# A change to a kernel

A Trainium2 kernel in Tile. Each change is traced through the code before it is run; then its result is given, and at the end why.

## The inputs

From the reference program:

~~~python
D_MODEL = 1024
BATCH = 1
SEQ = 256
DEPTH = 4
N_MIXERS = 4
N_HEADS = 8
HEAD_DIM = D_MODEL // N_HEADS
D_FF = 4 * D_MODEL
ROPE_THETA = 10000.0
NORM_EPS = 1e-6
NEG_INF = -1e30
NSA_KV_GROUPS = 2
NSA_HEADS_PER_GROUP = N_HEADS // NSA_KV_GROUPS
NSA_CMP_BLOCK = 32
NSA_CMP_STRIDE = 16
NSA_SEL_BLOCK = 64
NSA_SEL_TOPK = 16
NSA_WINDOW = 512
NSA_QBLOCK = 64
NSA_FORCE_BONUS = 1000.0
NSA_IN_DIM = N_HEADS * HEAD_DIM + 6 * NSA_KV_GROUPS * HEAD_DIM + 3 * N_HEADS
SB_QBLOCK = 128
CONV_WIDTH = 31
MOBA_BLOCK = 256
MOBA_TOPK = 3
MOBA_QBLOCK = 32
N_NSA = (DEPTH + 3) // 4
N_SB = (DEPTH + 2) // 4
N_CONV = (DEPTH + 1) // 4
N_MOBA = DEPTH // 4
kernel_name = 'hybrid_nsa_stickbreak_conformer_moba_trunk'
_drawn_inputs = setup_inputs
def setup_inputs(seed: int = 0) -> dict:
    key = jax.random.key(seed)
    keys = iter(jax.random.split(key, 32))
    def w(shape, fan_in):
        return jax.random.normal(next(keys), shape, jnp.float32) * (fan_in ** -0.5)
    def gain(shape):
        return 1.0 + 0.05 * jax.random.normal(next(keys), shape, jnp.float32)
    def small(shape, s):
        return s * jax.random.normal(next(keys), shape, jnp.float32)
    D, DH, L = D_MODEL, HEAD_DIM, NSA_CMP_BLOCK
    return {
        'x': jax.random.normal(next(keys), (BATCH, SEQ, D), jnp.float32),
        'attn_norm': gain((DEPTH, D)),
        'mlp_norm': gain((DEPTH, D)),
        'mlp_w_up': w((DEPTH, D, D_FF), D),
        'mlp_w_down': w((DEPTH, D_FF, D), D_FF),
        'nsa_w_in': w((N_NSA, D, NSA_IN_DIM), D),
        'nsa_q_norm': gain((N_NSA, DH)),
        'nsa_k_norm': gain((N_NSA, 3, DH)),
        'nsa_cmp_pos': small((N_NSA, 2, L, DH), 0.1),
        'nsa_w_cmp': w((N_NSA, 2, L, DH, DH), L * DH),
        'nsa_w_out': w((N_NSA, N_HEADS * DH, D), N_HEADS * DH),
        'sb_w_in': w((N_SB, D, 3 * N_HEADS * DH), D),
        'sb_w_out': w((N_SB, N_HEADS * DH, D), N_HEADS * DH),
        'conv_w_in': w((N_CONV, D, 2 * D), D),
        'conv_dw_w': w((N_CONV, CONV_WIDTH, D), CONV_WIDTH),
        'conv_dw_b': small((N_CONV, D), 0.02),
        'conv_ln_g': gain((N_CONV, D)),
        'conv_ln_b': small((N_CONV, D), 0.02),
        'conv_w_out': w((N_CONV, D, D), D),
        'moba_w_in': w((N_MOBA, D, 3 * N_HEADS * DH), D),
        'moba_q_norm': gain((N_MOBA, DH)),
        'moba_k_norm': gain((N_MOBA, DH)),
        'moba_w_out': w((N_MOBA, N_HEADS * DH, D), N_HEADS * DH),
    }
def setup_inputs(seed=0):
    import zlib
    import numpy as np
    out = dict(_drawn_inputs(seed))
    spreads = {}
    factors = {'nsa_q_norm': 3.948,
     'nsa_k_norm': 4.259,
     'conv_dw_b': 4.145,
     'conv_ln_g': 3.298,
     'conv_ln_b': 8.0,
     'moba_q_norm': 8.0,
     'moba_k_norm': 8.0}
    for name, (base, spread) in spreads.items():
        noise = np.random.default_rng([zlib.crc32(name.encode()), seed]).standard_normal(out[name].shape)
        drawn = base * np.exp(spread * noise) if base else spread * noise
        out[name] = __import__('jax').numpy.asarray(drawn.astype(out[name].dtype))
    for name, factor in factors.items():
        out[name] = (out[name] * factor).astype(out[name].dtype)
    return out
~~~

## The kernel

This version passes the check below. Parts that the changes do not touch are left out, as marked.

~~~python
import math
from contextlib import ExitStack
import numpy as np
import concourse.bass as bass
import concourse.tile as tile
from concourse import mybir
from concourse._compat import with_exitstack
F32 = mybir.dt.float32
F32R = mybir.dt.float32r
AF = mybir.ActivationFunctionType
ALU = mybir.AluOpType
AX = mybir.AxisListType
P = 128
S = 256
D = 1024
NT = S // P
KT = D // P
DFF = 4096
NH = 8
DH = 128
EPS = 1e-6
SCALE = DH ** -0.5
NEG = -1e30
CW = 31
NEG_SUM = -1e20
CU = 288
SUMS = ((0, 1, 2, 3), (4, 5), (6, 7))
CONV_PLAN = (
    (("stack", 0),),
# ... lines 30 to 43 stand in the diff
    [("kc", 0), ("kc", 1), ("vc", 0), ("vc", 1)],
    [("ks", 0), ("ks", 1), ("kw", 0), ("kw", 1)],
    [("q", 0), ("q", 1), ("q", 2), ("q", 3)],
    [("vs", 0), ("vw", 0), ("gates", 0)],
    [("vs", 1), ("vw", 1), ("q", 4)],
    [("q", 5), ("q", 6), ("q", 7)],
)
NSA_BASE = {"q": 0, "kc": 1024, "vc": 1280, "ks": 1536, "vs": 1792, "kw": 2048, "vw": 2304, "gates": 2560}
class Norm:
    pass
@with_exitstack
def trunk(ctx: ExitStack, tc: tile.TileContext, A: dict, out: bass.AP):
    nc = tc.nc
    const = ctx.enter_context(tc.tile_pool(name="const", bufs=1))
    rawp = ctx.enter_context(tc.tile_pool(name="rawp", bufs=3))
    hlp = ctx.enter_context(tc.tile_pool(name="hlp", bufs=8))
    act = ctx.enter_context(tc.tile_pool(name="act", bufs=2))
    sm = ctx.enter_context(tc.tile_pool(name="sm", bufs=4))
    ps = ctx.enter_context(tc.tile_pool(name="ps", bufs=2, space=bass.MemoryType.PSUM))
    def bank(tag, name):
        return ps.tile([P, 512], F32, tag=tag, bufs=4 if tag == "B" else 2, name=name)
    def start_norm(i):
        n = Norm()
        n.g = gains[:, i]
# ... lines 68 to 70 left out
    def split(hi, lo, src):
        a = nc.scalar.copy(hi, src)
        return a, nc.vector.tensor_sub(lo, src, hi.bitcast(F32))
    def prep(n, m):
# ... lines 75 to 77 left out
        nc.vector.scalar_tensor_tensor(lo, xr[:, m], n.g[:, m:m + 1], hi.bitcast(F32), op0=ALU.mult, op1=ALU.subtract)
# ... lines 79 to 84 left out
    def token_stats(n, tag):
        o = bank(tag, "ms")
# ... lines 87 to 92 left out
    def finish(m, o, n, scale=None):
        if scale is not None:
# ... lines 95 to 102 left out
        return [r[:, t:t + 1] for t in range(NT)]
    def broadcast_rows(dst, cols, tag):
        o = bank(tag, "bc")
        for t in range(NT):
            nc.tensor.matmul(o[:, t * P:(t + 1) * P], lhsT=cols[t].to_broadcast([P, P]), rhs=ident, start=t == 0,
                             stop=t == NT - 1, skip_group_check=True)
        if dst is None:
            return o
        nc.scalar.copy(dst, o[:, :S])
    def piece(src, n, parts, before=None):
        raw = rawp.tile([P, 2048], F32, tag="raw", name="raw")
        w = n // parts
        if before is None:
# ... lines 116 to 134 stand in the diff
                    views.append((wh[:, k * width:(k + 1) * width], wl[:, k * width:(k + 1) * width]))
        return views
    def mm3(o, aT, kt, t, w, first, last):
        wh, wl = w
# ... lines 139 to 147 stand in the diff
    def proj_T(aT, v, fs):
        os_ = [bank("B", "projT") for f in fs]
        for kt in range(KT):
            for o, f in zip(os_, fs):
                c = slice(f * P, (f + 1) * P)
                nc.tensor.matmul(o, lhsT=v[kt][0][:, c], rhs=aT[:, kt], start=kt == 0, stop=False)
                nc.tensor.matmul(o[:, :S], lhsT=v[kt][1][:, c], rhs=aT[:, kt, 0], start=False, stop=kt == KT - 1)
        return os_
    def mm3_T(o, w, aT, kt, first, last):
        wh, wl = w
        nc.tensor.matmul(o, lhsT=wh, rhs=aT[:, kt, 0], start=first, stop=False, skip_group_check=True)
        nc.tensor.matmul(o, lhsT=wh, rhs=aT[:, kt, 1], start=False, stop=False, skip_group_check=True)
        nc.tensor.matmul(o, lhsT=wl, rhs=aT[:, kt, 0], start=False, stop=last, skip_group_check=True)
    class Acc:
        def __init__(self):
            self.b = {}
        def add(self, m, w, aT, kt, first, last):
            if m // 2 not in self.b:
                self.b[m // 2] = bank("AC"[m // 4], f"acc{m // 2}")
            fs = slice(m * P, (m + 1) * P)
            mm3_T(self.tile(m), (w[0][:, fs], w[1][:, fs]), aT, kt, first and m % 2 == 0, last)
        def tile(self, m):
            return self.b[m // 2][:, (m % 2) * S:(m % 2 + 1) * S]
    class Out:
        def __init__(self, aT, w, n, early=4):
            self.aT, self.n = aT, n
            self.w, self.src = [], w
# ... lines 175 to 177 left out
        def load(self, parts):
            for i in parts:
                self.w += piece(self.src[:, i * 2048:(i + 1) * 2048], 2048, 2)
        def go(self, kts, ms):
            last = KT - 1 in kts
            pairs = [(m, kt) for m in ms for kt in kts] if last else [(m, kt) for kt in kts for m in ms]
            for m, kt in pairs:
                self.acc.add(m, self.w[kt], self.aT, kt, kt == 0, kt == KT - 1)
                if kt == KT - 1:
                    finish(m, self.acc.tile(m), self.n)
    def mlp(i, n, nxt_i, side=None):
        with tc.tile_pool(name=f"mlp{i}", bufs=2) as mp:
# ... lines 190 to 192 left out
            final = nxt_i is None
            nxt = None if final else start_norm(nxt_i)
            if final:
                rows = {}
                xs = [mp.tile([P, D], F32, tag=f"xs{t}", bufs=1, name=f"xs{t}") for t in range(NT)]
                rinv = sm.tile([P, NT], F32, tag="rinv", name="rinv")
            else:
                rinv = mp.tile([P, S], F32, tag="rinv", bufs=1, name="rinv")
            def stats():
                if final:
                    token_stats(n, "B")
                    nc.vector.reciprocal(rinv, n.me)
                    for t in range(NT):
                        for c in range(2):
                            pt = bank("B", "xt")
                            for k in range(4):
                                nc.tensor.transpose(pt[:, k * P:(k + 1) * P], xr[:, 4 * c + k, t * P:(t + 1) * P],
                                                    ident)
                            nc.scalar.copy(xs[t][:, c * 512:(c + 1) * 512], pt)
                else:
                    o = bank("B", "ms")
# ... lines 214 to 216 left out
            def up(j):
                v = col_chunk(A[f"up{i}"], j * 4096, 512)
                s = mp.tile([P, 4, S], F32, tag="s", name="s")
                os_ = []
                for f in range(4):
# ... lines 222 to 225 left out
                    nc.scalar.copy(b, o[:, S:])
                    nc.vector.tensor_add(s[:, f], o[:, :S], b)
                q = mp.tile([P, 4, S], F32, tag="q", name="q")
                nc.vector.scalar_tensor_tensor(q, s, 0.0, s, op0=ALU.max, op1=ALU.mult)
# ... lines 230 to 233 left out
            def down(j):
                w = []
                for h in range(2):
                    w += piece(A[f"down{i}"][:, (2 * j + h) * 2048:(2 * j + h + 1) * 2048], 2048, 2)
                u = uTs.pop(j)
                if final:
                    for h in range(2):
                        sl = slice(h * 512, (h + 1) * 512)
                        for t in range(NT):
                            if j == 0:
                                rows[t, h] = bank("AC"[h], f"dn{t}{h}")
# ... lines 245 to 247 left out
                            if j == 7:
                                nc.vector.scalar_tensor_tensor(xs[t][:, sl], rows[t, h], rinv[:, t:t + 1], xs[t][:, sl],
                                                               op0=ALU.mult, op1=ALU.add)
                                nc.sync.dma_start(out[t * P:(t + 1) * P, sl], xs[t][:, sl])
                    return
                pairs = [(m, k) for m in range(KT) for k in range(4)] if j == 7 else \
                    [(m, k) for k in range(4) for m in range(KT)]
                for m, k in pairs:
                    acc.add(m, w[k], u, k, j == 0 and k == 0, j == 7 and k == 3)
                    if j == 7 and k == 3:
                        finish(m, acc.tile(m), nxt, rinv)
            for j in range(9):
                if j < 8:
                    up(j)
                if j == 1:
                    stats()
                if j >= 1:
                    down(j - 1)
# ... lines 266 to 272 stand in the diff
            nc.sync.dma_start(g[:, i], bass.AP(tensor=a.tensor, offset=a.offset, ap=[[0, P], [DH, n], [1, DH]]))
        cs = st[:, 1024:].rearrange("p (t q i d) -> p t q i d", t=NT, q=2, i=2)
# ... lines 275 to 282 stand in the diff
    def head_scale(pool, v, nh, me, dst):
        sq = pool.tile([P, 4, DH], F32, tag="t2", bufs=3, name="sq")
        nc.scalar.activation(sq[:, :nh], v, AF.Square)
        ss = sm.tile([P, 4], F32, tag="ss", name="ss")
        nc.vector.tensor_reduce(ss[:, :nh], sq[:, :nh], axis=AX.X, op=ALU.add)
# ... lines 288 to 294 stand in the diff
            nc.vector.tensor_tensor(m1[:, :nh], v, g1, op=ALU.mult)
            nc.vector.tensor_tensor(m2[:, :nh].rearrange("p h (a b) -> p h a b", b=64), swapped(src, nh),
                                    g2.rearrange("p h (a b) -> p h a b", b=64), op=ALU.mult)
        else:
            for i in range(2):
                h2 = slice(2 * i, 2 * i + 2)
                nc.vector.tensor_tensor(m1[:, h2], v[:, h2], g1[i], op=ALU.mult)
                nc.vector.tensor_tensor(m2[:, h2].rearrange("p h (a b) -> p h a b", b=64),
                                        swapped(src[:, 2 * i * DH:], 2),
                                        g2[i].rearrange("p h (a b) -> p h a b", b=64), op=ALU.mult)
        nc.vector.tensor_add(m1[:, :nh], m1[:, :nh], m2[:, :nh])
        return m1
    def normed(pool, src, nh, me):
        rs = sm.tile([P, 4], F32, tag="rs4", name="rs4")
        v = src.rearrange("p (h d) -> p h d", d=DH)
        head_scale(pool, v, nh, me, rs[:, :nh])
        qn = pool.tile([P, 4 * DH], F32, tag="t2", bufs=3, name="qn")
        nc.vector.tensor_tensor(qn[:, :nh * DH].rearrange("p (h d) -> p h d", d=DH), v,
                                rs[:, :nh, None].to_broadcast([P, nh, DH]), op=ALU.mult)
        return qn[:, :nh * DH]
    def head_eps(n):
        got = []
        for t in range(NT):
            e = sm.tile([P, 1], F32, tag="heps", name="heps")
            nc.vector.tensor_scalar(e, n.me[:, t:t + 1], DH * EPS, None, op0=ALU.mult)
            got.append(e)
        return got
    def nsa(n, first):
        aT = n.xT
        nxt = start_norm(4)
        with tc.tile_pool(name="nsa", bufs=1) as sp:
            G = sp.tile([P, NT, 2, 4, DH], F32, name="G")
# ... lines 327 to 336 left out
            vcmp = sp.tile([32, DH], F32, name="vcmp")
            nc.vector.memset(kcat[:, :, 256:288], 0.0)
            nc.vector.memset(vcmp, 0.0)
            oT = act.tile([P, KT, 2, NT, P], F32R, tag="aT", name="oT")
            with tc.tile_pool(name="nsw", bufs=2) as wp:
                he, rx, nrx = [], [], []
                def stats():
                    token_stats(n, "B")
                    he.extend(head_eps(n))
                    rx.extend(rstd(n))
                    for t in range(NT):
                        r_ = sm.tile([P, 1], F32, tag="nrx", name="nrx")
# ... lines 349 to 359 stand in the diff
                    nc.vector.tensor_scalar(nrq[:, t, h0:h0 + nh], rq[:, t, h0:h0 + nh], -1.0, None, op0=ALU.mult)
                    r = rope(wp, src, nh, G[:, t, 0, 0:1].to_broadcast([P, nh, DH]),
# ... lines 362 to 376 stand in the diff
                        ts_ = slice(t * P, (t + 1) * P)
                        if not he:
                            stats()
                        if ci == 0:
                            kn = normed(wp, o[:, :256], 2, he[t])
                            r = rope(wp, kn, 2, G[:, t, 0, 1:2].to_broadcast([P, 2, DH]),
                                     G[:, t, 1, 1:2].to_broadcast([P, 2, DH]))
                            vc = wp.tile([P, 2, DH], F32, tag="vc", name="vc")
                            nc.scalar.mul(vc, o[:, 256:].rearrange("p (a b) -> p a b", b=P), rx[t])
                            transpose_to([(kcT[:, 0, :, ts_], (0, 2)), (kcT[:, 1, :, ts_], (2, 4))],
                                         [r[:, 0], r[:, 1], vc[:, 0], vc[:, 1]])
                        elif ci == 1:
                            kn = normed(wp, o, 4, he[t])
                            g1, g2 = ([G[:, t, i, 2 + k:3 + k].to_broadcast([P, 2, DH]) for k in range(2)]
                                      for i in range(2))
                            r = rope(wp, kn, 4, g1, g2, True)
# ... lines 393 to 395 left out
                        elif ci == 2:
                            queries(t, o, 0, 4)
                        elif ci == 5:
                            queries(t, o[:, :384], 5, 3)
                        else:
                            g = ci - 3
                            nc.scalar.mul(vv[:, t, :, g], o[:, :256].rearrange("p (a b) -> p a b", b=P), rx[t])
                            if ci == 3:
                                gt = wp.tile([P, 24], F32, tag="gt", name="gt")
                                nc.scalar.activation(gt, o[:, 256:280], AF.Exp, scale=nrx[t])
                                nc.vector.tensor_scalar(gt, gt, 1.0, None, op0=ALU.add)
                                nc.vector.reciprocal(gates[:, t].rearrange("p a b -> p (a b)"), gt)
                            else:
                                queries(t, o[:, 256:384], 4, 1)
# ... lines 410 to 415 stand in the diff
                        win = wp.tile([P, 960], F32, tag="win", bufs=1, name="win").rearrange(
                            "p (l g n) -> p l g n", g=2, n=15)
                        kc = kcT[:, kv]
                        for g in range(2):
                            src = bass.AP(tensor=kc.tensor, offset=kc.offset + g * S,
                                          ap=[kc.ap[0], [1, 32], [16, 15]])
                            nc.vector.tensor_tensor(win[:, :, g], src,
                                                    posT[:, kv, :, None].to_broadcast([P, 32, 15]), op=ALU.add)
                        pc = bank("B", "pc")
                        for hf in range(2):
                            raw = rawp.tile([P, 2048], F32, tag="raw", name="rawc")
                            nc.sync.dma_start(raw, A["nsa_cmp"][:, kv, hf * 2048:(hf + 1) * 2048])
                            for l in range(16):
                                ll = hf * 16 + l
# ... lines 430 to 435 stand in the diff
                            nc.tensor.transpose(pt[:, :30], kk[:30], ident[:30, :30])
                            for g in range(2):
                                nc.scalar.copy(kcat[:, g, 256:286], pt[:, :30])
                        else:
                            nc.scalar.copy(vcmp[:30], pc[:30, :DH])
                def scores(h, t):
                    g = h // 4
                    w = (1 + t) * P
                    q = qT[:, h, t * P:(t + 1) * P]
                    r_, nr = rq[:, t, h:h + 1], nrq[:, t, h:h + 1]
                    mx = sm.tile([P, 3], F32, tag="mx", name="mx")
                    if t == 0:
                        s0 = bank("B", "sc")
                        nc.tensor.matmul(s0[:, 256:288], lhsT=identr, rhs=mk[:, P + 32 * g:][:, :32],
                                         start=True, stop=False, skip_group_check=True)
                        nc.tensor.matmul(s0[:, :256], lhsT=identr, rhs=diag2, start=False, stop=False,
# ... lines 452 to 456 left out
                        views = [s0[:, :P], s0[:, P:256], s0[:, 256:288]]
                    else:
                        kb = kcat[:, g]
                        views = []
                        for br in range(2):
                            s0 = bank("B", f"sc{br}")
                            nc.tensor.matmul(s0[:, P:256], lhsT=identr, rhs=mk[:, :P], start=True, stop=False,
                                             skip_group_check=True)
                            if br == 0:
                                nc.tensor.matmul(s0[:, 256:288], lhsT=identr, rhs=mk[:, P + 64 + 32 * g:][:, :32],
# ... lines 467 to 475 left out
                            views.append(s0[:, :256])
                        views.append(cmp_view)
                    nc.vector.tensor_reduce(mx[:, 2:3], views[2], axis=AX.X, op=ALU.max)
                    nm = sm.tile([P, 3], F32, tag="nm", name="nm")
                    nc.vector.tensor_scalar(nm, mx, NEG_SUM, nr, op0=ALU.max, op1=ALU.mult)
                    pr = wp.tile([P, 544], F32, tag="pr", bufs=4, name="pr")
                    sums = sm.tile([P, 3], F32, tag="sums", name="sums")
                    for br, (a, b) in enumerate(((0, w), (w, 2 * w), (2 * w, 2 * w + 32))):
                        nc.scalar.activation(pr[:, a:b], views[br], AF.Exp, bias=nm[:, br:br + 1], scale=r_,
                                             accum_out=sums[:, br:br + 1])
                    co = sm.tile([P, 3], F32, tag="co", name="co")
                    nc.vector.tensor_scalar(co, sums, 1e-30, None, op0=ALU.max)
# ... lines 488 to 490 left out
                    nc.vector.tensor_tensor(v, v, co[:, 0:2, None].to_broadcast([P, 2, w]), op=ALU.mult)
                    nc.vector.tensor_scalar(pr[:, 2 * w:2 * w + 32], pr[:, 2 * w:2 * w + 32], co[:, 2:3], None,
                                            op0=ALU.mult)
                    return pr
                def mix(h, t, pr):
                    g = h // 4
                    nb = 1 + t
                    w = nb * P
                    pp = bank("C", "pp")
                    for i in range(2 * nb):
                        nc.tensor.transpose(pp[:, i * P:(i + 1) * P], pr[:, i * P:(i + 1) * P], ident)
                    PT = wp.tile([P, 4, P], F32, tag="PT", bufs=3, name="PT")
                    nc.scalar.copy(PT[:, :2 * nb], pp[:, :2 * w].rearrange("p (a b) -> p a b", b=P))
                    po = bank("C", "po")
                    nc.tensor.transpose(po[:32, :P], pr[:, 2 * w:2 * w + 32], ident)
                    PTc = wp.tile([32, P], F32, tag="PTc", bufs=3, name="PTc")
                    nc.scalar.copy(PTc, po[:32, :P])
                    ov = po[:, P:256]
                    for k in range(2 * nb):
# ... lines 510 to 524 stand in the diff
                tables()
                chunk(1)
                chunk(2)
                chunk(3)
                compress()
# ... lines 530 to 536 stand in the diff
                o.go(range(4), range(4, 8))
                o.go(range(4, 8), range(4, 8))
        return nxt
    def stick(n):
        aT = n.xT
        nxt = start_norm(5)
        with tc.tile_pool(name="sb", bufs=1) as sp, tc.tile_pool(name="sbw", bufs=2) as wp:
            mkr = sp.tile([P, 384], F32R, name="mkr")
            tri = sp.tile([P, 2, P], F32, name="tri")
            st = wp.tile([P, 384], F32, tag="e", bufs=3, name="st")
            nc.sync.dma_start(st, A["sb_mask"])
            nc.vector.tensor_copy(mkr, st)
            nc.sync.dma_start(tri, A["sb_tri"])
# ... lines 550 to 554 left out
            def stats():
                token_stats(n, "C")
                rx.extend(rstd(n))
                broadcast_rows(rbc, rx, "C")
            oT = act.tile([P, KT, 2, NT, P], F32R, tag="aT", name="oT")
            def heads_T(col, dst, h0, scale):
                v = col_chunk(A["sb_w"], col * 4096, 512)
                os_ = []
                for f in range(4):
# ... lines 564 to 569 left out
                    nc.scalar.copy(b, o[:, S:])
                    nc.vector.tensor_add(b, o[:, :S], b)
                    nc.vector.scalar_tensor_tensor(dst[:, h0 + f], b, scale, rbc, op0=ALU.mult, op1=ALU.mult)
            def values(col, hf):
                v = col_chunk(A["sb_w"], col * 4096, 512)
# ... lines 575 to 577 left out
            def weights(h):
                z = bank("B", "z")[:, :384]
                nc.tensor.matmul(z, lhsT=identr, rhs=mkr, start=True, stop=False, skip_group_check=True)
# ... lines 581 to 584 left out
                e = wp.tile([P, 384], F32, tag="e", bufs=3, name="e")
# ... lines 586 to 588 left out
                s_ = wp.tile([P, 384], F32, tag="sp", bufs=3, name="sp_")
                nc.vector.scalar_tensor_tensor(s_, z, 0.0, e, op0=ALU.max, op1=ALU.add)
                nc.tensor.matmul(z[:, :S], lhsT=tri[:, 0], rhs=s_[:, :S], start=False, stop=False,
                                 skip_group_check=True)
                nc.tensor.matmul(z[:, P:S], lhsT=tri[:, 1], rhs=s_[:, S:], start=False, stop=False,
                                 skip_group_check=True)
                nc.tensor.matmul(z[:, S:], lhsT=tri[:, 0], rhs=s_[:, S:], start=False, stop=True,
                                 skip_group_check=True)
                a = wp.tile([P, 384], F32, tag="a", bufs=4, name="a")
                nc.scalar.activation(a, z, AF.Exp)
                return a
            def mix(h, a):
                ov = bank("B", "ov")
# ... lines 602 to 612 left out
            o = Out(oT, A["sb_wo"], nxt)
            o.go(range(4), range(8))
            o.go(range(4, 8), range(8))
        return nxt
    def taps_tile(ch):
        w = tapp.tile([P, 4, 2, P], F32, tag=f"taps{ch}", name=f"taps{ch}")
        nc.vector.tensor_tensor(w.rearrange("p g m (c q) -> p (g m c) q", q=32),
                                eye[:, None, :].to_broadcast([P, 32, 32]),
                                tp[:, ch, :, None].to_broadcast([P, 32, 32]), op=ALU.mult)
        taps[ch] = w
    def conv(n):
        aT = n.xT
        nxt = start_norm(6)
        with tc.tile_pool(name="cv", bufs=1) as sp, tc.tile_pool(name="cvw", bufs=2) as wp, \
                tc.tile_pool(name="cvd", bufs=2, space=bass.MemoryType.DRAM) as dp:
            cw = sp.tile([P, KT, 3], F32, name="cw")
            nc.sync.dma_start(cw, A["conv_small"])
# ... lines 630 to 636 left out
            def stack(ch):
                dr = dp.tile([P, CU], F32, tag="dr", name="dr")
                nc.sync.dma_start(dr, up[:, ch])
# ... lines 640 to 643 left out
                ust[ch] = st
            def on_pe(ch):
                st = ust.pop(ch)
                for g in range(4):
                    o = bank("B", "cv")
                    for m in range(2):
                        nc.tensor.matmul(o[:, :S + 12], lhsT=taps[ch][:, g, m], rhs=st[:, g * CU + 16 * m:g * CU + 16 * m + S + 12],
                                         start=m == 0, stop=m == 1)
                    gs = slice(32 * g, 32 * g + 32)
                    nc.scalar.activation(ac[gs, ch], o[gs, 4 * g:4 * g + S], AF.Identity, bias=cw[gs, ch, 0:1])
                    for c in range(4):
                        if c != g:
                            nc.vector.tensor_tensor(ac[gs, ch], o[32 * c:32 * c + 32, 4 * c:4 * c + S], ac[gs, ch],
# ... lines 657 to 661 left out
            def sums(i):
                chs = SUMS[i]
                w = len(chs) * P
                pts = [bank("AC"[t], "uT") for t in range(NT)]
                for k, ch in enumerate(chs):
                    for t in range(NT):
                        nc.tensor.transpose(pts[t][:, k * P:(k + 1) * P], ac[:, ch, t * P:(t + 1) * P], ident)
# ... lines 669 to 675 left out
                if i == 0:
                    total(1)
                    nc.vector.tensor_scalar(nc_, su[:, :, 0], -1.0 / w, None, op0=ALU.mult)
                square(1)
                if i > 0:
                    total(1)
                square(0)
            outs = []
            def start_out(_):
                outs.append(Out(oT, A["conv_wo"], nxt, EARLY))
            def run(work):
                for kind, what in work:
                    {"stack": stack, "pe": on_pe, "sums": sums, "out": start_out}[kind](what)
            ahead = [col_chunk(A["conv_w"], 0, 512)]
            for c in range(4):
                v = ahead.pop(0)
# ... lines 692 to 697 stand in the diff
                        for kt in range(KT):
                            for m, (wi, xi) in enumerate(((0, 0), (0, 1), (1, 0))):
# ... lines 700 to 706 stand in the diff
                    ab = wp.tile([P, 2, S], F32, tag="ab", name="ab")
                    nc.vector.tensor_tensor(ab, o.rearrange("p (a b) -> p a b", a=2),
                                            rbc[:, None, :].to_broadcast([P, 2, S]), op=ALU.mult)
                    nc.scalar.activation(ab[:, 1], ab[:, 1], AF.Sigmoid)
                    nc.vector.tensor_mul(up[:, ch, CW - 1:CW - 1 + S], ab[:, 0], ab[:, 1])
                    run(CONV_PLAN[ch])
            mr = sm.tile([P, 2, NT], F32, tag="mr", name="mr")
            pre = sm.tile([P, 3, NT], F32, tag="lnp", name="lnp")
            ve = sm.tile([P, NT], F32, tag="ve", name="ve")
            d_ = sm.tile([P, NT], F32, tag="dm", name="dm")
            g = groups - 1
            for k, a in enumerate((su, s2)):
                nc.vector.tensor_reduce(pre[:, k], a[:, :, :g], axis=AX.X, op=ALU.add)
                nc.vector.tensor_scalar(pre[:, k], pre[:, k], 1.0 / D, None, op0=ALU.mult)
            nc.vector.tensor_add(pre[:, 2], pre[:, 0], nc_)
            nc.vector.scalar_tensor_tensor(d_, su[:, :, g], 1.0 / D, pre[:, 2], op0=ALU.mult, op1=ALU.add)
            nc.vector.scalar_tensor_tensor(mr[:, 0], su[:, :, g], 1.0 / D, pre[:, 0], op0=ALU.mult, op1=ALU.add)
            nc.vector.scalar_tensor_tensor(d_, d_, -1.0, d_, op0=ALU.mult, op1=ALU.mult)
            nc.vector.tensor_add(d_, d_, pre[:, 1])
            nc.vector.scalar_tensor_tensor(ve, s2[:, :, g], 1.0 / D, d_, op0=ALU.mult, op1=ALU.add)
            nc.vector.tensor_scalar(ve, ve, 0.0, EPS, op0=ALU.max, op1=ALU.add)
            nc.gpsimd.tensor_tensor(mr[:, 1], ve, nhalf[:, :NT], op=ALU.pow)
            rb = [broadcast_rows(None, [mr[:, i, t:t + 1] for t in range(NT)], "B") for i in range(2)]
            o = outs[0]
            for c0, w in STEPS:
                h = slice(c0, c0 + w)
                for k, op in enumerate((ALU.subtract, ALU.mult)):
                    nc.vector.tensor_tensor(ac[:, h], ac[:, h], rb[k][:, None, :S].to_broadcast([P, w, S]), op=op)
                for ch in range(c0, c0 + w):
                    nc.scalar.activation(ac[:, ch], ac[:, ch], AF.Silu, scale=cw[:, ch, 1:2], bias=cw[:, ch, 2:3])
# ... lines 737 to 740 left out
            o.go(range(4), range(8))
            o.go(range(4, 8), range(8))
        return nxt
    def moba(n):
        aT = n.xT
        nxt = start_norm(7)
        with tc.tile_pool(name="mb", bufs=1) as sp:
            G = sp.tile([P, NT, 2, 2, DH], F32, name="G")
            qT = sp.tile([P, NH, S], F32, name="qT")
            kT = sp.tile([P, NH, S], F32, name="kT")
            vv = sp.tile([P, NT, D], F32, name="vv")
            mkr = sp.tile([P, P], F32R, name="mkr")
            rq = sp.tile([P, NT, NH], F32, name="rq")
            oT = act.tile([P, KT, 2, NT, P], F32R, tag="aT", name="oT")
            with tc.tile_pool(name="mbw", bufs=2) as wp:
                st = wp.tile([P, 384], F32, tag="p2", bufs=4, name="st")
                he, rx = [], []
                def stats():
                    token_stats(n, "B")
                    he.extend(head_eps(n))
                    rx.extend(rstd(n))
# ... lines 762 to 768 stand in the diff
                    for t in range(NT):
                        o = os_[t]
                        if not he:
                            stats()
                        if ty == 1:
                            src = normed(wp, o, 4, he[t])
                        else:
                            src = o
# ... lines 777 to 786 stand in the diff
                    for t in range(NT):
                        nc.scalar.mul(vv[:, t, hf * 512:(hf + 1) * 512], os_[t], rx[t])
                def weights(h):
                    sc = bank("B", "sc")
                    nc.tensor.matmul(sc[:, P:384], lhsT=identr, rhs=mkr[:, None, :].to_broadcast([P, 2, P]), start=True,
                                     stop=False, skip_group_check=True)
                    nc.tensor.matmul(sc[:, :S], lhsT=qT[:, h, P:], rhs=kT[:, h], start=False, stop=False,
                                     skip_group_check=True)
                    nc.tensor.matmul(sc[:, S:384], lhsT=qT[:, h, :P], rhs=kT[:, h, :P], start=False, stop=True,
                                     skip_group_check=True)
                    nm = sm.tile([P, 2], F32, tag="nm", name="nm")
                    parts = ((1, slice(0, S)), (0, slice(S, 384)))
                    for t, sl in parts:
                        nc.vector.tensor_reduce(nm[:, t:t + 1], sc[:, sl], axis=AX.X, op=ALU.max)
                    nc.vector.scalar_tensor_tensor(nm, nm, -1.0, rq[:, :, h], op0=ALU.mult, op1=ALU.mult)
                    p = wp.tile([P, 384], F32, tag="p2", bufs=4, name="p")
                    sums = sm.tile([P, 2], F32, tag="sums", name="sums")
                    for t, sl in parts:
                        nc.scalar.activation(p[:, sl], sc[:, sl], AF.Exp, bias=nm[:, t:t + 1], scale=rq[:, t, h:h + 1],
                                             accum_out=sums[:, t:t + 1])
                    nc.vector.reciprocal(sums, sums)
                    for t, sl in parts:
                        nc.vector.tensor_scalar(p[:, sl], p[:, sl], sums[:, t:t + 1], None, op0=ALU.mult)
                    pp = bank("B", "pp")
                    for i, c in enumerate((S, 0, P)):
                        nc.tensor.transpose(pp[:, i * P:(i + 1) * P], p[:, c:c + P], ident)
                    pT = wp.tile([P, 384], F32, tag="pT", bufs=4, name="pT")
                    nc.scalar.copy(pT, pp[:, :384])
                    return pT
                def mix(h, pT):
                    ov = bank("B", "ov")
                    hs = slice(h * DH, (h + 1) * DH)
                    nc.tensor.matmul(ov[:, :S], lhsT=vv[:, 0, hs], rhs=pT[:, :S], start=True, stop=False)
                    nc.tensor.matmul(ov[:, P:S], lhsT=vv[:, 1, hs], rhs=pT[:, S:], start=False, stop=True)
                    split(oT[:, h, 0], oT[:, h, 1], ov[:, :S].rearrange("p (t c) -> p t c", c=P))
# ... lines 822 to 827 stand in the diff
                        mix(4 * hf + h, pT[h])
                o = Out(oT, A["moba_wo"], nxt)
                o.go(range(4), range(8))
                o.go(range(4, 8), range(8))
        return nxt
    xr = const.tile([P, KT, S], F32, name="xr")
    gains = const.tile([P, 8, KT], F32, name="gains")
    ident = const.tile([P, P], F32, name="ident")
    nc.scalar.dma_start(gains, A["norms"])
    nc.scalar.dma_start(ident, A["ident"])
    nhalf = const.tile([P, 4], F32, name="nhalf")
    nc.vector.memset(nhalf, -0.5)
# ... lines 840 to 842 left out
    feats = list(range(0, KT, 2))
    def load_x():
        m = feats.pop(0)
        nc.sync.dma_start(xr[:, m:m + 2], A["x"][:, m:m + 2])
        for i in range(2):
            prep(n, m + i)
    identr = const.tile([P, P], F32R, name="identr")
# ... lines 850 to 853 left out
    with tc.tile_pool(name="taps", bufs=1) as tapp:
        tp = tapp.tile([P, KT, 32], F32, name="tp")
        nc.sync.dma_start(tp, A["conv_taps"])
        eye = tapp.tile([P, 32], F32, name="eye")
        nc.sync.dma_start(eye, A["eye32"])
# ... lines 859 to 863 left out
def _chunks(w, cols):
    out = []
    for c in cols:
        a = np.concatenate([w[:, i:j] for i, j in c], axis=1)
        out.append(a.reshape(KT, P, -1).transpose(1, 0, 2).reshape(P, -1))
    return np.ascontiguousarray(np.concatenate(out, axis=1))
def _even(n, width=512):
    return [[(i, i + width)] for i in range(0, n, width)]
def _constants():
    half = DH // 2
    inv = (np.float32(10000.0) ** (-np.arange(half, dtype=np.float32) / np.float32(half))).astype(np.float32)
# ... lines 875 to 877 left out
    tab = np.stack([np.concatenate([c, c], 1) * r, np.concatenate([-s, s], 1) * r], 1)
    tab = np.stack([tab * SCALE, tab], 1)
    rope = np.ascontiguousarray(tab.reshape(NT, P, 2, 2, DH).transpose(1, 0, 2, 3, 4)).astype(np.float32)
# ... lines 881 to 885 left out
    for t in range(NT):
        for g in range(2):
# ... lines 888 to 890 left out
            mask.append(m)
# ... lines 892 to 894 left out
    tri = np.stack([np.where(i[:, None] >= i[None, :], -1.0, 0.0), np.full((P, P), -1.0)], 1).astype(np.float32)
    return {
        "ident": np.eye(P, dtype=np.float32), "rope": rope, "causal": causal,
        "nsa_mask": np.ascontiguousarray(mask.astype(np.float32)), "sb_mask": sbm, "sb_tri": np.ascontiguousarray(tri),
    }
def _layout(x):
# ... lines 901 to 910 left out
    for heads in NSA_CHUNKS:
        cols.append([(NSA_BASE[n] + i * DH, NSA_BASE[n] + (24 if n == "gates" else (i + 1) * DH)) for n, i in heads])
    w = f["nsa_w_in"][0]
    gates = [2560 + (b * NH + h) for h in range(NH) for b in (1, 2, 0)]
    a["nsa_w"] = _chunks(np.concatenate([w[:, :2560], w[:, gates]], axis=1), cols)
# ... lines 916 to 918 left out
    a["nsa_gain"], a["nsa_gsw"] = g, swap(g)
    g = np.concatenate([f["moba_q_norm"], f["moba_k_norm"]], axis=0)
    a["moba_gain"], a["moba_gsw"] = g, swap(g)
# ... lines 922 to 954 left out
~~~

## The check

Each version is built for the chip and then run in the instruction-level simulator with its race detector on. The run must end, and the outputs must be finite and agree with the reference within bounds. A version can fail by a data race, a semaphore race, a deadlock, NaN or inf, wrong values, a read of memory that it has not written, or a refusal by the build. The simulator fills memory that was never written with NaN and refuses most reads of bytes that still belong to an earlier tile. Tile gives a tile its slot at its first write; tiles of one tag take their slots in the order in which the code first writes them, while other ready work may be reordered; a deadlock over slots is found when the kernel is built.

## Change 1, to the kernel above

~~~diff
--- before.py
+++ after.py
@@ -30,14 +30,17 @@
     (("stack", 1),),
     (("stack", 2),),
     (("stack", 3),),
-    (("stack", 4), ("pe", 0)),
-    (("stack", 5), ("pe", 1)),
-    (("stack", 6), ("pe", 2), ("pe", 3)),
-    (("stack", 7), ("sums", 0), ("pe", 4), ("pe", 5), ("sums", 1), ("pe", 6), ("pe", 7), ("out", 0), ("sums", 2)),
+    (("stack", 4), ("pe", 0), ("pe", 1)),
+    (("stack", 5), ("pe", 2)),
+    (("stack", 6), ("pe", 3), ("pe", 4), ("sums", 0)),
+    (("stack", 7), ("pe", 5), ("sums", 1), ("pe", 6), ("pe", 7), ("out", 0), ("sums", 2)),
 )
 EARLY = 1
 LATE = 8
 STEPS = ((0, 1), (1, 1), (2, 2), (4, 2), (6, 2))
+TURNS = (6,)
+UNITS = ((4, 0), (4, 1)) + tuple((h, t) for t in range(2) for h in range(5, 8))
+M1 = 3
 LAG = 1
 UPF = 2
 NSA_CHUNKS = (
@@ -116,19 +119,19 @@
             nc.sync.dma_start(raw[:, :n], src)
         got = []
         for i in range(parts):
-            if before is not None:
-                before()
-                nc.sync.dma_start(raw[:, i * w:(i + 1) * w], src[:, i * w:(i + 1) * w])
             wh = hlp.tile([P, 1024], F32R, tag="wh", name="wh")
             wl = hlp.tile([P, 1024], F32R, tag="wl", name="wl")
             r = raw[:, i * w:(i + 1) * w]
+            if before is not None:
+                before()
+                nc.sync.dma_start(r, src[:, i * w:(i + 1) * w])
             nc.scalar.copy(wh[:, :w], r)
             nc.vector.tensor_sub(wl[:, :w], r, wh[:, :w].bitcast(F32))
             got.append((wh, wl))
         return got
-    def col_chunk(w, off, width, before=None):
+    def col_chunk(w, off, width, before=None, halves=(0, 1)):
         views = []
-        for half in range(2):
+        for half in halves:
             n = 4 * width
             for wh, wl in piece(w[:, off + half * n:off + (half + 1) * n], n, 2, before):
                 for k in range(2):
@@ -139,9 +142,15 @@
         nc.tensor.matmul(o, lhsT=aT[:, kt, 0, t, :], rhs=wh, start=first, stop=False)
         nc.tensor.matmul(o, lhsT=aT[:, kt, 0, t, :], rhs=wl, start=False, stop=False)
         nc.tensor.matmul(o, lhsT=aT[:, kt, 1, t, :], rhs=wh, start=False, stop=last)
+    waiting = []
+    def flush():
+        while waiting:
+            waiting.pop(0)()
     def proj(aT, views, width, tags):
         os_ = [bank(tag, "proj") for tag in tags]
         for kt in range(KT):
+            if kt in TURNS and waiting:
+                waiting.pop(0)()
             for t in range(NT):
                 mm3(os_[t][:, :width], aT, kt, t, views[kt], kt == 0, kt == KT - 1)
         return os_
@@ -266,7 +275,7 @@
                     if side is not None:
                         side(j - 1)
             return nxt
-    def gain_tables(G, tabs, gains, gsw, n):
+    def gain_tables(eng, G, tabs, gains, gsw, n):
         st = rawp.tile([P, 2048], F32, tag="raw", name="tabs")
         g = st[:, :2 * n * DH].rearrange("p (i n d) -> p i n d", i=2, n=n)
         for i, a in enumerate((gains, gsw)):
@@ -275,8 +284,8 @@
         nc.sync.dma_start(cs, tabs)
         for t in range(NT):
             for i in range(2):
-                nc.gpsimd.tensor_tensor(G[:, t, i, 0], g[:, i, 0], cs[:, t, 0, i], op=ALU.mult)
-                nc.gpsimd.tensor_tensor(G[:, t, i, 1:], g[:, i, 1:],
+                eng.tensor_tensor(G[:, t, i, 0], g[:, i, 0], cs[:, t, 0, i], op=ALU.mult)
+                eng.tensor_tensor(G[:, t, i, 1:], g[:, i, 1:],
                                         cs[:, t, 1, i][:, None, :].to_broadcast([P, n - 1, DH]), op=ALU.mult)
     def swapped(a, nh):
         return bass.AP(tensor=a.tensor, offset=a.offset + 64, ap=[a.ap[0], [DH, nh], [-64, 2], [1, 64]])
@@ -288,7 +297,7 @@
         nc.vector.tensor_scalar(ss[:, :nh], ss[:, :nh], me, None, op0=ALU.add)
         nc.gpsimd.tensor_tensor(dst, ss[:, :nh], nhalf[:, :nh], op=ALU.pow)
     def rope(pool, src, nh, g1, g2, shape4=None):
-        m1 = pool.tile([P, 4, DH], F32, tag="m1", name="m1")
+        m1 = pool.tile([P, 4, DH], F32, tag="m1", bufs=M1, name="m1")
         m2 = pool.tile([P, 4, DH], F32, tag="t2", bufs=3, name="m2")
         v = src.rearrange("p (h d) -> p h d", d=DH)
         if shape4 is None:
@@ -349,11 +358,13 @@
                         nc.vector.tensor_scalar(r_, rx[t], -1.0, None, op0=ALU.mult)
                         nrx.append(r_)
                 def transpose_to(dsts, srcs):
-                    pt = bank("B", "pt")
-                    for i, s_ in enumerate(srcs):
-                        nc.tensor.transpose(pt[:, i * P:(i + 1) * P], s_, ident)
-                    for d_, (a, b) in dsts:
-                        nc.scalar.copy(d_, pt[:, a * P:b * P].rearrange("p (a b) -> p a b", b=P))
+                    def go():
+                        pt = bank("B", "pt")
+                        for i, s_ in enumerate(srcs):
+                            nc.tensor.transpose(pt[:, i * P:(i + 1) * P], s_, ident)
+                        for d_, (a, b) in dsts:
+                            nc.scalar.copy(d_, pt[:, a * P:b * P].rearrange("p (a b) -> p a b", b=P))
+                    waiting.append(go)
                 def queries(t, src, h0, nh):
                     v = src.rearrange("p (h d) -> p h d", d=DH)
                     head_scale(wp, v, nh, he[t], rq[:, t, h0:h0 + nh])
@@ -362,15 +373,20 @@
                              G[:, t, 1, 0:1].to_broadcast([P, nh, DH]))
                     transpose_to([(qT[:, h0:h0 + nh, t * P:(t + 1) * P], (0, nh))], [r[:, h] for h in range(nh)])
                 kcT = wp.tile([P, 2, 2, S], F32, tag="kcT", bufs=1, name="kcT")
+                ahead = []
                 offs = [0]
                 for heads in NSA_CHUNKS:
                     offs.append(offs[-1] + 8 * sum(24 if m == "gates" else DH for m, _ in heads))
                 def chunk(ci):
                     width = (offs[ci + 1] - offs[ci]) // 8
-                    views = col_chunk(A["nsa_w"], offs[ci], width, first if ci == 0 else None)
                     if ci == 0:
-                        gain_tables(G, A["rope"], A["nsa_gain"], A["nsa_gsw"], 4)
-                        nc.vector.tensor_copy(identr, ident)
+                        views = col_chunk(A["nsa_w"], 0, width, first)
+                        ahead.extend(col_chunk(A["nsa_w"], offs[1], width, None, (0,)))
+                        gain_tables(nc.vector, G, A["rope"], A["nsa_gain"], A["nsa_gsw"], 4)
+                    elif ci == 1:
+                        views = ahead + col_chunk(A["nsa_w"], offs[1], width, None, (1,))
+                    else:
+                        views = col_chunk(A["nsa_w"], offs[ci], width)
                     os_ = proj(aT, views, width, "AC")
                     for t in range(NT):
                         o = os_[t]
@@ -410,6 +426,7 @@
                 def tables():
                     nc.sync.dma_start(mks, A["nsa_mask"])
                     nc.vector.tensor_copy(mk, mks)
+                    nc.gpsimd.tensor_copy(identr, ident)
                     nc.sync.dma_start(posT, A["nsa_pos"])
                 def compress():
                     for kv in range(2):
@@ -430,6 +447,7 @@
                                 nc.tensor.matmul(pc[:30, :DH], lhsT=win[:, ll].rearrange("p a b -> p (a b)"),
                                                  rhs=raw[:, l * DH:(l + 1) * DH], start=ll == 0, stop=ll == 31)
                         if kv == 0:
+                            flush()
                             kk = wp.tile([32, DH], F32, tag="kk", bufs=1, name="kk")
                             nc.scalar.copy(kk[:30], pc[:30, :DH])
                             pt = bank("B", "pt")
@@ -510,15 +528,14 @@
                         nc.tensor.matmul(ov, lhsT=vv[:, k % nb, k // nb, g], rhs=PT[:, k], start=k == 0, stop=False)
                     nc.tensor.matmul(ov, lhsT=vcmp, rhs=PTc, start=False, stop=True)
                     split(oT[:, h, 0, t], oT[:, h, 1, t], ov)
-                def attend(units, between=()):
-                    between = list(between)
+                def attend(units, first=None):
                     held = []
                     for i, (h, t) in enumerate(units):
+                        if first and i in first:
+                            first[i]()
                         held.append((h, t, scores(h, t)))
                         if i >= LAG:
                             mix(*held.pop(0))
-                        if between and i % 2:
-                            between.pop(0)()
                     for u in held:
                         mix(*u)
                 chunk(0)
@@ -530,7 +547,7 @@
                 attend([(h, t) for t in range(NT) for h in range(4)])
                 chunk(4)
                 chunk(5)
-                attend([(h, t) for t in range(NT) for h in range(4, 8)])
+                attend(UNITS, {2: flush})
                 o = Out(oT, A["nsa_wo"], nxt)
                 o.go(range(4), range(4))
                 o.go(range(4, 8), range(4))
@@ -692,6 +709,7 @@
                 if c < 3:
                     ahead.append(col_chunk(A["conv_w"], (c + 1) * 4096, 512))
                 for f in range(2):
+                    ch = 2 * c + f
                     o = bank("B", "ab")
                     for i in range(2):
                         fs = slice((2 * i + f) * P, (2 * i + f + 1) * P)
@@ -700,7 +718,6 @@
                                 nc.tensor.matmul(o[:, i * S:(i + 1) * S], lhsT=v[kt][wi][:, fs], rhs=aT[:, kt, xi],
                                                  start=kt == 0 and m == 0 and i == 0, stop=kt == KT - 1 and m == 2,
                                                  skip_group_check=True)
-                    ch = 2 * c + f
                     if ch == 0:
                         token_stats(n, "C")
                         broadcast_rows(rbc, rstd(n), "C")
@@ -762,7 +779,7 @@
                 def heads(col, dst, h0, ty):
                     v = col_chunk(A["moba_w"], col * 4096, 512)
                     if col == 0:
-                        gain_tables(G, A["rope"], A["moba_gain"], A["moba_gsw"], 2)
+                        gain_tables(nc.vector, G, A["rope"], A["moba_gain"], A["moba_gsw"], 2)
                         nc.sync.dma_start(st[:, :P], A["causal"])
                         nc.vector.tensor_copy(mkr, st[:, :P])
                     os_ = proj(aT, v, 512, "AC")
@@ -777,10 +794,12 @@
                             head_scale(wp, o.rearrange("p (h d) -> p h d", d=DH), 4, he[t], rq[:, t, h0:h0 + 4])
                         r = rope(wp, src, 4, G[:, t, 0, ty:ty + 1].to_broadcast([P, 4, DH]),
                                  G[:, t, 1, ty:ty + 1].to_broadcast([P, 4, DH]))
-                        pt = bank("B", "pt")
-                        for h in range(4):
-                            nc.tensor.transpose(pt[:, h * P:(h + 1) * P], r[:, h], ident)
-                        nc.scalar.copy(dst[:, h0:h0 + 4, t * P:(t + 1) * P], pt.rearrange("p (a b) -> p a b", b=P))
+                        def go(r=r, t=t):
+                            pt = bank("B", "pt")
+                            for h in range(4):
+                                nc.tensor.transpose(pt[:, h * P:(h + 1) * P], r[:, h], ident)
+                            nc.scalar.copy(dst[:, h0:h0 + 4, t * P:(t + 1) * P], pt.rearrange("p (a b) -> p a b", b=P))
+                        waiting.append(go)
                 def values(col, hf):
                     v = col_chunk(A["moba_w"], col * 4096, 512)
                     os_ = proj(aT, v, 512, "AC")
@@ -822,6 +841,7 @@
                 for hf in range(2):
                     heads(3 * hf, kT, 4 * hf, 1)
                     heads(3 * hf + 1, qT, 4 * hf, 0)
+                    flush()
                     pT = [weights(4 * hf + h) for h in range(4)]
                     values(3 * hf + 2, hf)
                     for h in range(4):
~~~

### Trace

**1. The hunks, in order.**
- CONV_PLAN: `("pe", 1)`, `("pe", 2)`, `("pe", 4)` and `("sums", 0)` change place. New constants are `TURNS = (6,)`, `UNITS` and `M1 = 3`.
- `piece`: `before()` and the DMA move below the `wh`/`wl` tile() calls. `col_chunk` gains `halves`.
- `waiting`/`flush` are new. `proj` pops at most one closure, at kt 6.
- `gain_tables` takes an engine; both callers pass `nc.vector`.
- `rope`: tag `m1` gets 3 slots.
- `transpose_to` no longer issues; it appends `go`.
- `chunk`: chunk 1's half 0 is loaded during chunk 0. `identr` is now written in `tables()` by GpSimd.
- `compress`: `flush()` runs when kv == 0.
- `attend`: a dictionary of calls. The second use is `attend(UNITS, {2: flush})`.
- conv: `ch` is computed earlier.
- moba: the `pt` transposes are deferred, with `flush()` before `weights`.

**2. CONV_PLAN.** `sums(0)` needs channels 0 to 3. Stage 4 runs pe 0 and 1, stage 5 runs pe 2, and stage 6 runs pe 3, pe 4, then `sums` 0. `sums(1)` needs 4 and 5, and `("pe", 5)` stands before it. `sums(2)` comes after pe 6 and 7. Each `on_pe(ch)` follows its `stack(ch)`: pe 4 is in stage 6 and stack 4 in stage 4. At most five `ust` entries are alive, at stage 4 after `stack` 4, and that was also the peak before. This ordering holds on the printed lines; where `taps[ch]` is called from is left out.

**3. `piece` and `halves`.** Tile gives a slot at the first write, so moving the tile() calls above `before()` takes nothing early. `r` covers the same columns as the old slice. For chunk 1, width is 512 and n is 2048; half 0 gives kt 0..3 into `ahead`, and half 1 gives kt 4..7. `ahead + ...` therefore has eight views in kt order. Slots of `wh`: chunk 0 takes 4 and `ahead` takes 2, so 6 of 8. Raw: two loads for chunk 0, one for `ahead`, and `tabs` is the fourth of 3 slots. It reuses the first, whose readers are the splits of chunk 0, already issued. No cycle arises.

**4. Engines and `identr`.** The gain products on VectorE read two SBUF inputs, both starting at partition 0, so the different-quadrant hang in the Trainium skill's VectorE page does not apply. The GpSimd copy of `ident` is SBUF to SBUF. The printed users of `identr` are `scores`, stick's `weights` and moba's `weights`, all issued after `tables()`. Closures use `ident`. Closed.

**5. Closure variables.** Could `go` see changed names? In `transpose_to`, `dsts` and `srcs` are arguments of one call and the callers pass built lists. In moba, `r` and `t` are bound as defaults, while `dst` and `h0` belong to that `heads` call. Nothing binds late.

**6. The queue through the first four chunks.** The third call, for ci == 1, stands in left-out lines; one call per t is assumed.
- chunk 0: `waiting` is empty in `proj`; afterwards [0t0, 0t1].
- chunk 1: kt 6 pops 0t0; afterwards [0t1, 1t0, 1t1].
- chunk 2: pops 0t1; afterwards [1t0, 1t1, 2t0, 2t1].
- chunk 3: pops 1t0, adds none.
- compress, kv 0: `flush()` empties the list.

`compress` reads `kcT` for `win` before the flush, but 0t0 and 0t1 were issued in chunks 1 and 2, so both halves of `kcT` have writers. `kcat` and `qT` heads 0..3 are written by the flush, ahead of the first `attend`. The two `vc` tiles fit their two slots.

**7. Does `m1` deadlock in chunk 2?** The sixth `m1` (2t1) wants the slot of the third (1t0), whose last reader is a transpose issued in chunk 3's `proj`, later in the code. Does that transpose depend on the sixth `m1`? Chunk 3's matmuls need `aT`, `wh`/`wl` (slots from chunk 1) and banks A and C (chunk 1's slots, since there are two per tag). Its `pt` takes a B slot with no earlier B tile stuck. Chunk 3's `tensor_sub` does not touch `m1` and may be reordered ahead of the stalled write. So there is a tight delay but no printed cycle, provided the scheduler moves that work. This remains a small deadlock risk.

**8. The queue through chunks 4 and 5.** After compress the list is empty, and the first `attend` passes no flush and queues nothing.
- chunk 4: `proj` finds nothing to pop. Then `queries(t, o[:, 256:384], 4, 1)` runs for t = 0 and 1, so [4t0, 4t1].
- chunk 5: `if kt in TURNS and waiting` is true once, at kt 6, and pops 4t0 only. Then `queries(t, o[:, :384], 5, 3)` adds two, so [4t1, 5t0, 5t1].

Live `m1` tiles are three in three slots, so there is no stall here.

**9. Are the queries there for `UNITS`?** `UNITS` begins (4, 0), (4, 1), (5, 0).
- i = 0: `0 in {2: flush}` is false. `scores(4, 0)` reads `qT[:, 4, 0:128]`, which 4t0 wrote. Good.
- i = 1: no flush. `scores(4, 1)` takes `q = qT[:, h, t * P:(t + 1) * P]`, that is `qT[:, 4, 128:256]`.

The only writer of those bytes is closure 4t1, through `nc.scalar.copy(d_, ...)` with `d_ = qT[:, 4:5, 128:256]`. It is still in `waiting`, and `flush` comes at i = 2, one unit later. Tile draws dependencies from the order in which code issues accesses, so it makes this a read followed by a write and does not move the write forward. `rq` and `nrq` are written directly in `queries`, so only `qT` is missing. The score matmuls with `q` stand in left-out lines, but `q` has no other purpose there.

**10. Could something else have filled that part?** The chunk 2 calls write heads 0..3 and chunk 5 writes 5..7. No memset of `qT` is printed. The read takes bytes never written under this tile: NaN fill, or an earlier tile's bytes. It does not depend on the schedule.

**11. moba.** Col 0 queues two; col 1 pops one and queues two; `flush()` empties before `weights`. Peak `m1` is three. `values` finds an empty list, and the second `hf` repeats this. Every `qT` and `kT` part is issued before its reads.

**12. Weighing.** The premature read of `qT[:, 4, 128:256]` in the second unit is certain on every schedule. NaN would follow from it, but the unwritten read is met first. The `m1` pressure of step 7 is a lesser possibility that would show at build. The forecast is a failure by reading memory that was not yet written.

Verdict before the run: it reads memory that it has not written, or goes out of bounds (chance of passing: 4 in 100).

### Result

The version read memory that it had not written, or went out of bounds.

~~~text
RuntimeError: Attempt to read data for sbuf tensor qT_95 (id: 20) accessed memory that's uninitialized
~~~

## Trying a fix

Step 9 of the trace found this fault: `qT_95` is likely the attention tile whose part `qT[:, 4, 128:256]` the second entry of `UNITS` reads while its closure still waits. The flush must come before unit 1; key 1 suffices and keeps the deferral past unit 0.

~~~diff
--- before.py
+++ after.py
@@ -548,5 +548,5 @@
                 chunk(4)
                 chunk(5)
-                attend(UNITS, {2: flush})
+                attend(UNITS, {1: flush})
                 o = Out(oT, A["nsa_wo"], nxt)
                 o.go(range(4), range(4))
~~~

Unit 0 needs only the closure popped in chunk 5, and the flush now issues the other three before `scores(4, 1)`. Each takes a B slot that its own copy frees, beside one score bank of unit 0, so four slots suffice. The build already passed over the `m1` pressure. The remaining risk is a fault in conv or moba that this read hid, or in left-out lines such as the calls of `taps_tile`; the printed order there looks sound. Chance of passing: 88 in 100.

The patched version passed the check.

The run confirms that the early read was the fault and that no further fault in the check lay behind it; the patched version was not run on a chip. The patch cures the fault. It gives up a little deferral: 5t0 and 5t1 are issued one unit earlier than under key 2. Of the two, (5, 0) at i = 2 needs only 5t0; 5t1 is first needed by (5, 1) at i = 5. A second entry such as 5 in `TURNS` would also issue 4t1 in time, within chunk 5's `proj`, but would pop earlier in the other chunks too.

## Why change 1 failed

The rule comes from the code: a closure issues nothing until it is called, and Tile orders accesses as the code issues them. In the original kernel `transpose_to` wrote at once, which protected the read.

The fault would be real on a chip too (not run): the score matmul is issued before the copy that fills its operand, so it would take whatever bytes lay there.

The trace in hindsight. The trace's forecast was right, and steps 8 and 9 decided it. One clause of step 6 is loose: by its own list closure 1t0 is popped in chunk 3, so the flush in `compress` issues only 1t1, 2t0 and 2t1. All are still issued before the first `attend`, so the forecast does not change.

Step 7's open doubt is settled for the build: the failing version was built and reached simulation, so the `m1` slots gave no deadlock. The patched version keeps that same tight reuse and passed. Step 6 assumed one chunk 1 call per t, and step 9 had the score matmuls in left-out lines; the message and the passing run fit both.

To carry over. When writes are deferred into a queue of closures, count the queue at each pop and check, for every reader in the new order, that each closure that writes any of the bytes it reads has been called before it.
